# A change to a kernel

A Trainium2 kernel in raw Bass. Each change is traced through the code before it is run; then its result is given, and at the end why.

## The inputs

From the reference program:

~~~python
D_MODEL = 2048
BATCH = 1
SEQ = 256
DEPTH = 1
GRID_W = 64
CTX_LEN = 256
N_MIXERS = 3
N_LAYERS_A = (DEPTH + 2) // N_MIXERS
N_LAYERS_B = (DEPTH + 1) // N_MIXERS
N_LAYERS_C = DEPTH // N_MIXERS
NORM_EPS = 1e-6
ROPE_THETA = 10000.0
SSM_D_INNER = 2 * D_MODEL
SSM_HEAD_DIM = 64
SSM_HEADS = SSM_D_INNER // SSM_HEAD_DIM
SSM_STATE = 128
SSM_GROUPS = 8
SSM_CONV = 3
SSM_CHUNK = 128
SSM_CONV_DIM = SSM_D_INNER + 2 * SSM_GROUPS * SSM_STATE
SSM_IN_DIM = SSM_D_INNER + SSM_CONV_DIM + 2 * SSM_HEADS
HEAD_DIM = 128
WIN_HEADS = D_MODEL // HEAD_DIM
WIN_KV_HEADS = 4
WINDOW = 128
BLOCK = 128
DIFF_HEADS = D_MODEL // (2 * HEAD_DIM)
MOE_GROUPS = 4
MOE_EXPERTS_PER_GROUP = 8
MOE_EXPERTS = MOE_GROUPS * MOE_EXPERTS_PER_GROUP
MOE_TOP_K = 2
MOE_D_FF = D_MODEL // 4
MOE_BLOCK = 128
F32 = jnp.float32
kernel_name = "hybrid_ssd_swa_diffattn_hmoe_dit"
~~~

The reference program's inputs, by name, type and shape:

~~~text
x: float32 [1, 256, 2048]
c: float32 [1, 2048]
ctx: float32 [1, 256, 2048]
c_ctx: float32 [2048]
ada_w: float32 [1, 2048, 12288]
ada_b: float32 [1, 12288]
norm_g: float32 [1, 2, 2048]
ssm_w_in: float32 [1, 2048, 10368]
ssm_conv_w: float32 [1, 3, 6144]
ssm_conv_b: float32 [1, 6144]
ssm_a_log: float32 [1, 2, 64]
ssm_dt_bias: float32 [1, 2, 64]
ssm_d: float32 [1, 64]
ssm_norm_g: float32 [1, 4096]
ssm_w_out: float32 [1, 4096, 2048]
win_w_qkv: float32 [0, 2048, 3072]
win_q_g: float32 [0, 128]
win_k_g: float32 [0, 128]
win_sinks: float32 [0, 16]
win_w_out: float32 [0, 2048, 2048]
diff_w_qkv: float32 [0, 2048, 6144]
diff_q_g: float32 [0, 128]
diff_k_g: float32 [0, 128]
diff_lam: float32 [0, 4, 128]
diff_subln_g: float32 [0, 256]
diff_w_out: float32 [0, 2048, 2048]
moe_w_group: float32 [1, 2048, 4]
moe_b_group: float32 [1, 4]
moe_w_expert: float32 [1, 2048, 32]
moe_b_expert: float32 [1, 32]
moe_w_gate: float32 [1, 32, 2048, 512]
moe_w_up: float32 [1, 32, 2048, 512]
moe_w_down: float32 [1, 32, 512, 2048]
~~~

## The kernel

This version passes the check below. Parts that the changes do not touch are left out, as marked.

~~~python
from contextlib import ExitStack
import numpy as np
import concourse.bass as bass
from concourse import mybir
F32 = mybir.dt.float32
F32R = mybir.dt.float32r
I32 = mybir.dt.int32
U32 = mybir.dt.uint32
ALU = mybir.AluOpType
ACT = mybir.ActivationFunctionType
AX_X = mybir.AxisListType.X
P = 128
# ... lines 13 to 30 left out
SLOTS = 64
def build(nc, t):
    D = t["x"].shape[2]
    L = t["x"].shape[1]
    LC = t["ctx"].shape[1]
    T = L + LC
    KC = D // P
    TT = L // P
    DI = t["ssm_norm_g"].shape[1]
    IC = DI // P
    HEADS = t["ssm_d"].shape[1]
# ... lines 42 to 47 left out
    FF = t["moe_w_gate"].shape[3]
    FC = FF // P
    ROWS = 2 * L
    RPAD = ROWS + SLOTS
# ... lines 52 to 73 left out
    QW = KC // 2
    NQ = 2
    DW = FC // 2
    NT = 2 * NQ + DW
# ... lines 78 to 93 left out
    with ExitStack() as ctx:
        def sb(name, shape, dt=F32):
            return ctx.enter_context(nc.sbuf_tensor(name, shape, dt))
        def sem(name):
            return ctx.enter_context(nc.semaphore(name))
        ident = sb("ident", [P, P])
        ones = sb("ones", [P, P])
        tri_up = sb("tri_up", [P, P])
        tri_lo = sb("tri_lo", [P, P])
# ... lines 103 to 129 left out
        def at(name, kb, shape, dt=F32):
            size = int(np.prod(shape[1:])) * 4
            assert kb * KB + size <= ARENA, name
            return nc.alloc_sbuf_tensor_at(name, shape, dt, offset=base + int(kb * KB))
# ... lines 134 to 167 left out
        yh = at("yh", 32, [P, IC, L], F32R)
        yl = at("yl", 0, [P, IC, L], F32R)
        ysq = at("ysq", 152, [P, 2, L])
        a2c = arow[:, 0:ADA2]
        a2row = arow[0:ADA2, P:2 * P]
        gate_b = at("gate_b", 164, [P, D])
        shift_c, scale_c = a2c[:, KC:2 * KC], a2c[:, 2 * KC:3 * KC]
        scale_p = at("scale_p", 190.75, [P, KC])
        shift_p = at("shift_p", 190.875, [P, KC])
        rprod = at("rprod", 161, [P, KC, NG + NE])
        rsum = at("rsum", 163.5, [P, NG + NE])
        rstdB = at("rstdB", 191, [P, TT, P])
        rrow = at("rrow", 44, [P, ROWS])
        x1 = at("x1", 136, [P, TT, D])
        xg2 = at("xg2", 120, [P, TT, D])
        sqr1 = at("sqr1", 154, [P, 1536])
        x1T = at("x1T", 172, [P, KC, L])
        rw = at("rw", 188, [P, KC, NG + NE])
        rbias = at("rbias", 190.5, [P, NG + NE])
        iota_r = at("iota_r", 194, [P, RPAD])
        strict = at("strict", 193, [P, P])
        iota_e = at("iota_e", 51, [P, NE])
        iota_g = at("iota_g", 51.25, [P, NE])
        rt = at("rt", 48, [P, TT, 11, NE])
        pick = at("pick", 186, [P, TT, 3, NE])
        rs = at("rs", 184, [P, 16, NE])
        ridx = at("ridx", 187, [P, TT, 2, 8], U32)
        onehot = at("onehot", 32, [P, TT, ROWS], F32R)
        x1h = [at(f"x1h{i}", kb, [P, D], F32R) for i, kb in enumerate((36, 120))]
        x1l = at("x1l", 16, [P, TT, D], F32R)
        tokdiag = at("tokdiag", 36, [P, TT, 4, P])
        tokrow = at("tokrow", 40, [P, 4, L])
        xgT = at("xgT", 52, [P, KC, RPAD])
        wt = [at(f"wt{j}", kb, [P, 2 * D]) for j, kb in enumerate((88, 104, 152, 168, 120, 0))]
        osb = at("osb", 16, [P, 2, 512])
        gate5_h = at("gate5_h", 24, [P, 2, 512])
        xe = at("xe", 44, [P, KC, SLOTS])
        gsb = at("gsb", 28, [P, FF])
        gTb = at("gTb", 184, [P, L])
        wpair = at("wpair", 185, [P, 2, L])
        slot = at("slot", 193.5, [P, P])
        itab = at("itab", 188, [1, 6 * TAB], I32)
# ... lines 210 to 217 stand in the diff
        cum_d = nc.dram_tensor("cum_d", (P, L), F32, kind="Internal").ap()
        yh_d = nc.dram_tensor("yh_d", (DI, L), F32, kind="Internal").ap()
        yl_d = nc.dram_tensor("yl_d", (DI, L), F32, kind="Internal").ap()
        mod_d = nc.dram_tensor("mod_d", (ADA2, P), F32, kind="Internal").ap()
        s_pack = sem("s_pack")
        s_small = sem("s_small")
        s_x = [sem(f"s_xin{i}") for i in range(2)]
        s_fr = [sem(f"s_fr{i}") for i in range(6)]
        s_const = sem("s_const")
        s_raw = [sem(f"s_raw{i}") for i in range(RAW)]
        s_ptr = sem("s_ptr")
        s_cvec = sem("s_cvec")
        s_ssq = sem("s_ssq")
        s_mean = sem("s_mean")
        s_rms = sem("s_rms")
        s_rstd = sem("s_rstd")
        s_xn = sem("s_xn")
        s_xt = sem("s_xt")
        s_xteV = sem("s_xteV")
        s_xteA = sem("s_xteA")
        s_ada = [sem(f"s_adaq{i}") for i in range(4)]
        s_bT = sem("s_bT")
        s_h = sem("s_h")
        s_hh = sem("s_hh")
        s_hl = sem("s_hl")
        s_hi = sem("s_hi")
        s_lo = sem("s_lo")
        s_win = sem("s_win")
        s_wh = sem("s_wh")
        s_kfree = sem("s_kfree")
        s_drain = sem("s_drain")
        s_cvA = sem("s_cvA")
        s_cvB = sem("s_cvB")
        s_th = sem("s_th")
        s_prod = sem("s_prod")
        s_T = sem("s_T")
        s_Tev = sem("s_Tev")
        s_dx = sem("s_dx")
        s_dtx = sem("s_dtx")
        s_dabs = sem("s_dabs")
        s_dexp = sem("s_dexp")
# ... lines 259 to 285 left out
        s_xTV = sem("s_xTV")
        s_x1h = sem("s_x1h")
        s_x1l = sem("s_x1l")
        s_xgM = sem("s_xgM")
        s_yout = sem("s_yout")
        s_yst = [sem(f"s_yst{i}") for i in range(2)]
        s_a1e = sem("s_a1e")
        s_a1T = sem("s_a1T")
        s_azero = sem("s_azero")
        s_asum = sem("s_asum")
        s_aadd = sem("s_aadd")
        s_ads = sem("s_ads")
        s_yld = [sem(f"s_yld{i}") for i in range(GROUPS)]
        s_ysq = sem("s_ysq")
        s_yss = sem("s_yss")
        s_yt = sem("s_yt")
        s_ysum = sem("s_ysum")
        s_a2 = sem("s_a2")
        s_a2T = sem("s_a2T")
        s_a2r = sem("s_a2r")
        s_mod = sem("s_mod")
        s_modb = sem("s_modb")
        s_xres = sem("s_xres")
        s_x1a = sem("s_x1a")
        s_x1 = sem("s_x1")
        s_logit = sem("s_logit")
        s_gmax = sem("s_gmax")
        s_gexp = sem("s_gexp")
        s_ediff = sem("s_ediff")
        s_eexp = sem("s_eexp")
        s_pick = sem("s_pick")
        s_rank = sem("s_rank")
        s_tabc = sem("s_tabc")
        s_tabr = sem("s_tabr")
        s_place = sem("s_place")
        s_rwl = sem("s_rwl")
        s_iota = sem("s_iota")
        s_xg = sem("s_xg")
        s_xgA = sem("s_xgA")
        s_tab = sem("s_tab")
        s_v = sem("s_v")
# ... lines 327 to 332 stand in the diff
        s_gs = sem("s_gs")
        s_hd = sem("s_hd")
        s_dn = [sem(f"s_dn{h}") for h in range(2)]
        s_diag = sem("s_diag")
        s_tbl = sem("s_tbl")
        s_osb = sem("s_osb")
        s_gTb = sem("s_gTb")
        s_cm = [sem(f"s_cm{h}") for h in range(2)]
        s_acc2 = sem("s_acc2")
        s_g5 = sem("s_g5")
        s_out = [sem(f"s_out{i}") for i in range(2)]
        block = ctx.enter_context(nc.Block())
        def a_view(slot):
            return raw[:, slot, :].rearrange("p (k n) -> p k n", k=4)
        def w_view(ring, slot):
            return ring[:, slot, :].rearrange("p (k n) -> p k n", k=KC)
        def front_tile(pos):
            j = FSLOT[pos]
            return raw[:, j, :] if j < RAW else fr[j - RAW][:, :]
        def front_sem(pos):
            j = FSLOT[pos]
            return s_raw[j] if j < RAW else s_fr[j - RAW]
        def raw_of(pos):
            return pos % RAW
        def raw_count(idx3, pos):
            return 16 * (idx3 + pos // RAW + 1)
        POS = {x: i for i, x in enumerate(LOADS)}
        def group_raw(g):
            return PRE // RAW + (len(LOADS) // RAW) * g
        @block.sync
        def _(sp):
            def front_load(pos):
                if pos == DT_POS:
                    src = w_in[:, :, DT0:DT0 + P]
                    dst = front_tile(pos).rearrange("p (k n) -> p k n", k=KC)
                else:
                    a = pos - (pos > DT_POS)
                    src = ada_tile(A1_ORDER[a // 4], a % 4)
                    dst = front_tile(pos).rearrange("p (k n) -> p k n", k=4)
                sp.dma_start(dst, src).then_inc(front_sem(pos), 16)
            def front_free(pos):
# ... lines 374 to 390 left out
            def slot_free(g, pos, first):
                if pos >= RAW:
                    (kind, n), bg = LOADS[pos - RAW], g
                elif not first:
# ... lines 395 to 402 left out
            def group_loads(g, first=False):
                for pos, (kind, n) in enumerate(LOADS):
                    if first and pos == 0:
                        continue
                    slot_free(g, pos, first)
# ... lines 408 to 414 left out
            group_loads(0, first=True)
# ... lines 416 to 423 left out
            for i, (nb, q) in enumerate(OTILES):
# ... lines 425 to 447 left out
                if i == OLAST[1] + 2:
                    sp.dma_start(x1[:, :, :], t["x"][0].rearrange("(t p) d -> p t d", p=P)).then_inc(s_xres, 16)
# ... lines 450 to 454 left out
            def up_gate(e, j):
                src, q = (w_gate, w_up)[j % 2], j // 2
                sp.dma_start(wt[j][:, :].rearrange("p (c n) -> p c n", c=QW),
                             src[e, :, QW * q:QW * q + QW, :].rearrange("o p c n -> (o p) c n")).then_inc(s_wt[j], 16)
            def down(e, w):
                sp.dma_start(wt[2 * NQ + w][:, :].rearrange("p (f n) -> p f n", f=2),
                             w_down[e, :, 2 * w:2 * w + 2, :].rearrange("o p f n -> (o p) f n")).then_inc(s_wt[2 * NQ + w], 16)
            sp.wait_ge(s_win, M_END)
            for j in range(2 * NQ):
# ... lines 464 to 473 left out
            for h in range(2):
                sp.dma_start(gate5_h[SLOTS * h:SLOTS * h + SLOTS, :, :],
                             mod_d[3 * KC:4 * KC, :].rearrange("(c h a) p -> h c (a p)", c=2, h=2)[h].partition_broadcast(SLOTS)).then_inc(s_g5, 16)
# ... lines 477 to 479 left out
            with sp.Fori(1, nrun) as r:
                e = sp.value_load(itab[0:1, bass.ds(r, 1)], min_val=0, max_val=NE - 1)
                last = sp.value_load(itab[0:1, bass.ds(r + 3 * TAB, 1)], min_val=0, max_val=TAB)
                for j in range(2 * NQ):
                    sp.wait_ge(s_gu[j % 2], last * NQ + (j // 2 + 1))
                    up_gate(bass.ds(e, 1), j)
                for w in range(DW):
                    for h in range(2):
                        sp.wait_ge(s_dn[h], last * FC + (2 * w + 2))
                    down(bass.ds(e, 1), w)
            for q in range(4 * TT):
                nb, tt = q % 4, q // 4
                sp.wait_ge(s_acc2, nblk * (4 * TT) + (4 + q + 1))
                sp.dma_start(t["out"][0, tt * P:(tt + 1) * P, nb * 512:nb * 512 + 512], x1[:, tt, nb * 512:nb * 512 + 512]).then_inc(s_out[q % 2], 16)
# ... lines 494 to 496 left out
        def _(pool):
            pool.memset(ident[:, :], 0.0).then_inc(s_const, 1)
# ... lines 499 to 502 left out
            pool.affine_select(out=ident[:, :], in_=ident[:, :], compare_op=ALU.not_equal, fill=1.0, base=0,
# ... lines 504 to 506 left out
            pool.affine_select(out=tri_lo[:, :], in_=ones[:, :], compare_op=ALU.is_ge, fill=0.0, base=0,
# ... lines 508 to 510 left out
            for i in range(2):
                rows = slice(HEADS * i, HEADS * (i + 1))
                pool.dma_start(cum_d[rows, :], dtw[rows, 6, 0:L]).then_inc(s_yst[i], 16)
# ... lines 514 to 570 left out
            pool.tensor_tensor(x1l[:, 1, :], x1[:, 1, :], x1h[1][:, :].bitcast(F32), ALU.subtract).then_inc(s_x1l, 1)
            pool.memset(xgT[:, :, ROWS:RPAD], 0.0).then_inc(s_iota, 1)
        @block.scalar
        def _(act):
# ... lines 575 to 600 left out
            for tt in (0, 2):
                act.activation(xrows[:, tt, :], xrows[:, tt, :], ACT.Copy, scale=rstd[:, tt:tt + 1]).then_inc(s_xn, 1)
            for k in range(1, KC, 2):
                act.wait_ge(s_xt, k + 1)
                act.activation(xnT[:, k, :], banks[k % 2][:, :], ACT.Copy).then_inc(s_xteA, 1)
            def round_rows(j):
                for k in range(4 * j, 4 * j + 4):
                    act.wait_ge(s_h, 2 * k + 2)
                    act.activation(hTh[:, k, :], xnT[:, k, :], ACT.Copy).then_inc(s_hh, 1)
            def conv_hi(g, n):
# ... lines 611 to 615 left out
                act.activation(whi[:, (n + 1) % 2, :], raw[:, raw_of(pos), :], ACT.Copy).then_inc(s_hi, 1)
# ... lines 617 to 619 left out
            act.activation(whi[:, 0, :], front_tile(DT_POS), ACT.Copy).then_inc(s_hi, 1)
# ... lines 621 to 652 left out
            def out_hi(i):
# ... lines 654 to 658 left out
                for j in range(4):
                    last = act.activation(whi[:, m % 2, 512 * j:512 * j + 512], raw[:, raw_of(OUT0 + i), 512 * j:512 * j + 512], ACT.Copy,
                                          scale=ngcol[:, 4 * q + j:4 * q + j + 1])
                last.then_inc(s_hi, 1)
            def turn_store(g, n):
                i = TURN_AT[n]
                act.wait_ge(s_T, NTURN * g + (i + 1))
                if n == 0:
                    act.activation(btok[:, :, :], TURN[:, 0:2 * P].rearrange("p (t n) -> p t n", t=2), ACT.Copy).then_inc(s_Tev, 1)
                else:
                    c = CHUNKS[n][1]
                    act.activation(xtok[:, :, P * c:P * c + P], TURN[:, :].rearrange("p (t n) -> p t n", t=4), ACT.Copy).then_inc(s_Tev, 1)
# ... lines 671 to 679 left out
            def steps(g, w, ssd):
                s = g - 1
                for n in range(NCH):
# ... lines 683 to 711 left out
                    if ssd and n == 2:
                        act.wait_ge(s_st, s + 1)
                        act.activation(st[:, 0, :], STK[0][:, :], ACT.Copy)
                        act.activation(st[:, 1, :], STK[1][:, :], ACT.Copy).then_inc(s_stev, 1)
                    if w and n in (2, 4, 7):
                        turn_store(g, {2: 0, 4: 2, 7: 5}[n])
            steps(0, True, False)
            with act.Fori(1, GROUPS - 1) as g:
                steps(g, True, True)
            steps(GROUPS - 1, True, True)
            steps(GROUPS, False, True)
            def square(c0, c1, out, count):
                for tt in range(TT):
                    act.wait_ge(s_x1, count + (tt if c0 else 0))
                    act.wait_ge(s_ssq, 4 + tt + (2 if c0 else 0))
                    act.activation(sqr1[:, 0:c1 - c0], x1[:, tt, c0:c1], ACT.Square, accum_out=ssq[:, out + tt:out + tt + 1]).then_inc(s_ssq, 1)
            for i in range(NCH + 1, NOT):
                out_hi(i)
                if i == OLAST[2] + 2:
                    act.wait_ge(s_mean, 2)
                    act.activation(rms[:, 4:6], ssq[:, 0:2], ACT.Sqrt).then_inc(s_rms, 1)
            for nb in range(3):
                for h in range(2):
                    act.wait_ge(s_xT, 2 * nb + h + 1)
                    act.activation(x1T[:, 4 * nb + 2 * h:4 * nb + 2 * h + 2, :], banks[2 * nb + h][:, :].rearrange("p (k t) -> p k t", k=2),
                                   ACT.Copy).then_inc(s_xTA, 1)
            square(0, 1536, 2, 6)
            square(1536, 2048, 6, 7)
            act.wait_ge(s_mean, 4)
            act.activation(rms[:, 6:8], ssq[:, 4:6], ACT.Sqrt).then_inc(s_rms, 1)
            for tt in range(TT):
                act.activation(x1h[1 - tt][:, :], x1[:, 1 - tt, :], ACT.Copy).then_inc(s_x1h, 1)
            for tt in range(TT):
                act.wait_ge(s_gmax, tt + 1)
                act.activation(rt[:, tt, 3, 0:NG], rt[:, tt, 0, 0:NG], ACT.Exp, bias=rt[:, tt, 2, 8:9],
                               accum_out=rt[:, tt, 3, 8:9]).then_inc(s_gexp, 1)
            for tt in range(TT):
                act.wait_ge(s_ediff, tt + 1)
                act.activation(rt[:, tt, 3, 10:11], rt[:, tt, 3, 9:10], ACT.Exp).then_inc(s_eexp, 1)
            for k in range(KC):
                act.wait_ge(s_xgM, k + 2)
                act.activation(xgT[:, k, 0:ROWS], xgT[:, k, 0:ROWS], ACT.Identity, bias=shift_p[:, k:k + 1]).then_inc(s_xgA, 1)
# ... lines 754 to 765 stand in the diff
        @block.vector
        def _(dve):
            chained = [0]
            def ch(ins):
                chained[0] += 1
                ins.then_inc(s_v, 1)
                dve.wait_ge(s_v, chained[0])
            dve.wait_ge(s_ptr, 1)
            ch(dve.tensor_copy(packs[:, :, :].rearrange("p a b -> p (a b)"), banks[3][:, 0:3 * P]))
            dve.tensor_scalar(tapc[:, 0:2, :], packs[:, 1, 0:96].rearrange("p (a b) -> p a b", a=2), 0.5, None, ALU.mult)
            dve.tensor_scalar(tapc[:, 2:4, :], packs[:, 2, 0:96].rearrange("p (a b) -> p a b", a=2), 0.5, None, ALU.mult)
            dve.tensor_scalar(cvec[:, :, :], packs[:, 0, 96:128].rearrange("p (s k) -> p k s", s=2), 0.5, None,
                              ALU.mult).then_inc(s_cvec, 1)
            dve.wait_ge(s_cvec, 2)
            ch(dve.scalar_tensor_tensor(cvec[:, :, :], cth[:, :, :], 1.0, cvec[:, :, :], ALU.add, ALU.mult))
            dve.wait_ge(s_const, 7)
            dve.tensor_copy(cpad[:, :, 0:2], cvec[:, :, :]).then_inc(s_cvec, 1)
            dve.tensor_reduce(sel[:, :], ident[:, :].rearrange("p (i s) -> p s i", s=32)[:, 0:2, :], AX_X, ALU.add).then_inc(s_cvec, 1)
            dve.wait_ge(s_small, 48)
            for h in range(2):
                dve.tensor_copy(dcol[64 * h:64 * h + 64, :], drow[64 * h:64 * h + 64, h:HEADS:2])
            dve.wait_ge(s_ssq, 4)
            dve.tensor_scalar(ssq[:, 4:8], ssq[:, 0:4], 1.0 / D, EPS, ALU.mult, ALU.add).then_inc(s_mean, 1)
            dve.wait_ge(s_rms, 1)
            dve.reciprocal(rstd[:, 0:4], rms[:, 0:4]).then_inc(s_rstd, 1)
            dve.wait_ge(s_rstd, 1)
            for tt in (1, 3):
                dve.tensor_scalar(xrows[:, tt, :], xrows[:, tt, :], rstd[:, tt:tt + 1], None, ALU.mult).then_inc(s_xn, 1)
            def ada_rows(n):
                blk = A1_ORDER[n]
                for i in range(4):
                    dve.wait_ge(s_ada[i], 4 * n + 4)
                if n >= 2:
                    dve.wait_ge(s_a1T, n - 1)
                dve.tensor_copy(a1rows[:, n % 2, :], banks[5 + n % 2][:, :]).then_inc(s_a1e, 1)
            def modulated(j):
                lo_a, hi_a = 4 * j, KC + 4 * j
                dve.wait_ge(s_a1T, 2 * j + 2)
                for a in (lo_a, hi_a):
                    ch(dve.tensor_tensor(adac[:, a:a + 4, :], ADAK[:, 2 * a:2 * a + 8].rearrange("p (a s) -> p a s", s=2),
                                         adab[:, a:a + 4].unsqueeze(2).broadcast_to([P, 4, 2]), ALU.add))
# ... lines 807 to 831 left out
            def out_lo(i):
# ... lines 833 to 836 left out
                for j in range(4):
                    cols = slice(512 * j, 512 * j + 512)
                    last = dve.scalar_tensor_tensor(wlo[:, m % 2, cols], raw[:, raw_of(OUT0 + i), cols], ngcol[:, 4 * q + j:4 * q + j + 1],
                                                    whi[:, m % 2, cols].bitcast(F32), ALU.mult, ALU.subtract)
# ... lines 841 to 929 left out
            def masked(g):
# ... lines 931 to 935 left out
                dve.tensor_tensor(cbm[:, 1, 0:P], c0[:, 0:P], tri_lo[:, :], ALU.mult)
                dve.tensor_copy(cbm[:, 1, P:2 * P], c1[:, 0:P])
                dve.tensor_tensor(cbm[:, 1, 2 * P:WC], c1[:, P:L], tri_lo[:, :], ALU.mult).then_inc(s_cbm, 1)
            def drain(g, n):
                kind = CHUNKS[n][0]
                slot, bank = n % 2, banks[(n + 1) % 2]
                if kind == "z":
                    dve.wait_ge(s_win, NCH * g + (n + 2))
                    dve.wait_ge(s_prod, NCH * g + (n - 1))
                    dve.tensor_scalar(cv[:, slot, 0:L], bank[:, 0:L], 0.5, None, ALU.mult).then_inc(s_drain, 1)
# ... lines 946 to 948 left out
                u = bank[:, 0:q * L].rearrange("p (q t) -> p q t", q=q)
# ... lines 950 to 1068 left out
                        ada_columns(g, 1)
                    if ssd and w and n == 1:
                        weights(s, 0)
                    if w and n == 1:
                        conv_lo(g, 3)
                    if w and not ssd and n == 0:
                        ada_sum(g, 0)
                    if w and n in ADA_AFTER:
                        ada_sum(g, ADA_AFTER[n])
            def ada_sum(g, j):
                pos = POS[("a", j)]
                dve.wait_ge(s_raw[raw_of(pos)], raw_count(group_raw(g), pos))
                tile = a_view(raw_of(pos))
                if j % 4 == 0 and not (isinstance(g, int) and g == 0 and j == 0):
                    dve.wait_ge(s_asum, 2 * g + j // 4)
                for i in range(4):
                    column = cvec[:, 4 * (j % 4) + i, 0:1]
                    if j % 4 == 0 and i == 0:
                        dve.tensor_scalar(arow[:, :], tile[:, i, :], column, None, ALU.mult).then_inc(s_aadd, 1)
                    else:
                        dve.wait_ge(s_aadd, NADD * g + (4 * j + i))
                        dve.scalar_tensor_tensor(arow[:, :], tile[:, i, :], column, arow[:, :], ALU.mult, ALU.add).then_inc(s_aadd, 1)
            def ada_columns(g, j):
                dve.wait_ge(s_asum, 2 * g + (j + 1))
                col = packs[:, 0, bass.ds(GROUPS * g + (ADA1 + 4 * j), 4)]
                dve.tensor_tensor(col, ADAC[:, 8 * j:8 * j + 8:2], col, ALU.add).then_inc(s_ads, 1)
            dve.wait_ge(s_const, 6)
            steps(0, True, False)
            with dve.Fori(1, GROUPS - 1) as g:
                steps(g, True, True)
            steps(GROUPS - 1, True, True)
            steps(GROUPS, False, True)
            def leave(nb):
                dve.wait_ge(s_win, M_OUT + OLAST[nb] + 1)
                for tt in range(TT):
                    dve.tensor_tensor(xg2[:, tt, 512 * nb:512 * nb + 512], banks[2 * nb + tt][:, :], gate_b[:, 512 * nb:512 * nb + 512],
                                      ALU.mult).then_inc(s_x1a, 1)
            def residual(nb):
                cols = slice(512 * nb, 512 * nb + 512)
                dve.wait_ge(s_x1a, 2 * nb + 2)
                for tt in range(TT):
# ... lines 1110 to 1115 stand in the diff
                dve.tensor_tensor(rw[:, :, :], rw[:, :, :], scale_c.unsqueeze(2).broadcast_to([P, KC, NG + NE]), ALU.mult).then_inc(s_rprep, 1)
            for i in range(NCH, NOT):
                out_lo(i)
                if i == OLAST[0] + 2:
                    dve.wait_ge(s_modb, 48)
                for nb in range(3):
                    if i == OLAST[nb] + 2:
                        leave(nb)
                if i == OLAST[1] + 7:
                    routing_weights()
                if i == OLAST[2] + 2:
                    dve.wait_ge(s_yt, 1)
                    dve.tensor_scalar(ssq[:, 0:2], banks[0][:, 0:2], 1.0 / DI, EPS, ALU.mult, ALU.add).then_inc(s_mean, 1)
                    dve.wait_ge(s_yt, 2)
                    dve.tensor_tensor(rbias[:, :], rbias[:, :], banks[1][:, 0:NG + NE], ALU.add).then_inc(s_rprep, 1)
                if i == OLAST[2] + 3:
                    dve.wait_ge(s_rms, 2)
                    dve.reciprocal(rstd[:, 4:6], rms[:, 4:6]).then_inc(s_rstd, 1)
                    dve.wait_ge(s_rstd, 2)
                    dve.wait_ge(s_xres, 16)
                if OLAST[2] + 3 <= i < OLAST[2] + 6:
                    residual(i - OLAST[2] - 3)
            leave(3)
            residual(3)
            for h in range(2):
                dve.wait_ge(s_xT, 7 + h)
                dve.tensor_copy(x1T[:, 12 + 2 * h:14 + 2 * h, :], banks[h][:, :].rearrange("p (k t) -> p k t", k=2)).then_inc(s_xTV, 1)
            dve.wait_ge(s_ssq, 8)
            dve.tensor_tensor(ssq[:, 4:6], ssq[:, 2:4], ssq[:, 6:8], ALU.add).then_inc(s_mean, 1)
            dve.wait_ge(s_mean, 3)
            dve.tensor_scalar(ssq[:, 4:6], ssq[:, 4:6], 1.0 / D, EPS, ALU.mult, ALU.add).then_inc(s_mean, 1)
            dve.wait_ge(s_rms, 3)
            dve.reciprocal(rstd[:, 6:8], rms[:, 6:8]).then_inc(s_rstd, 1)
            dve.wait_ge(s_rstd, 3)
            for tt in range(TT):
                dve.tensor_scalar(rstdB[:, tt, :], ones[:, :], rstd[:, 6 + tt:7 + tt], None, ALU.mult).then_inc(s_rstd, 1)
            def inc(ins):
                chained[0] += 1
                ins.then_inc(s_v, 1)
            def done():
                dve.wait_ge(s_v, chained[0])
# ... lines 1157 to 1209 left out
            dve.tensor_tensor(x1l[:, 0, :], x1[:, 0, :], x1h[0][:, :].bitcast(F32), ALU.subtract).then_inc(s_x1l, 1)
# ... lines 1211 to 1232 left out
            for q in range(1, L // SLOTS):
                ch(dve.scalar_tensor_tensor(rs[:, NB, :], rs[:, CNT, :], float(q * SLOTS), rs[:, NB, :], ALU.is_gt, ALU.add))
# ... lines 1235 to 1242 left out
            inc(dve.scalar_tensor_tensor(rs[:, OFF, :], rs[:, BBEG, :], -float(SLOTS), rs[:, START, :], ALU.mult, ALU.add))
# ... lines 1244 to 1261 left out
            ch(dve.scalar_tensor_tensor(rs[:, COL, 1:2], pidx[:, 0:1], float(SLOTS), rs[:, COL, 3:4], ALU.mult, ALU.add))
            ch(dve.tensor_scalar(rs[:, COL, 1:2], rs[:, COL, 1:2], float(ROWS), None, ALU.min))
            dve.tensor_copy(rs[:, COL, 2:3], rs[:, BEND, NE - 1:NE]).then_inc(s_tabc, 1)
            dve.wait_ge(s_xg, 1)
            dve.tensor_copy(rrow[:, :], banks[1][:, :]).then_inc(s_xgM, 1)
            dve.wait_ge(s_xgM, 1)
            for k in range(KC):
                dve.wait_ge(s_xg, k + 2)
                dve.scalar_tensor_tensor(xgT[:, k, 0:ROWS], banks[4 + k % 4][:, :], scale_p[:, k:k + 1], rrow[:, :],
                                         ALU.mult, ALU.mult).then_inc(s_xgM, 1)
                if k == 11:
                    dve.wait_ge(s_tabr, 1)
                    dve.tensor_copy(itab[0:1, :], banks[3][0:1, 0:6 * TAB]).then_inc(s_tab, 1)
            for tt in range(TT):
                dve.wait_ge(s_gexp, tt + 1)
                dve.wait_ge(s_eexp, tt + 1)
                r = rt[:, tt, 3, 10:11]
                ch(dve.scalar_tensor_tensor(rt[:, tt, 10, 0:1], r, 1.0, rt[:, tt, 3, 8:9], ALU.add, ALU.mult))
                ch(dve.reciprocal(rt[:, tt, 10, 1:2], rt[:, tt, 10, 0:1]))
                ch(dve.tensor_tensor(rt[:, tt, 10, 2:3], rt[:, tt, 10, 1:2], r, ALU.mult))
            dve.wait_ge(s_xgA, KC)
            dve.wait_ge(s_iota, 5)
            dve.wait_ge(s_tab, 1)
            nblk = dve.value_load(itab[0:1, 2 * TAB:2 * TAB + 1], min_val=2, max_val=TAB)
            def rows_of(start):
                dve.tensor_copy(xe[:, :, :], xgT[:, :, bass.ds(start, SLOTS)]).then_inc(s_xe, 1)
            for tt in range(TT):
                for i, v in enumerate((rt[:, tt, 6, 8:9], rt[:, tt, 6, 9:10], rt[:, tt, 10, 1:2], rt[:, tt, 10, 2:3])):
                    ch(dve.tensor_scalar(tokdiag[:, tt, i, :], ident[:, :], v, None, ALU.mult))
            ch(dve.tensor_scalar(blkdiag[:, 0, :], ident[:, :], rs[:, COL, 1:2], None, ALU.mult))
            dve.tensor_scalar(blkdiag[:, 1, :], ident[:, :], rs[:, COL, 4:5], None, ALU.mult).then_inc(s_diag, 1)
            ch(dve.tensor_scalar(pslot[:, 0:1], pidx[:, 0:1], float(SLOTS), None, ALU.is_ge))
            ch(dve.scalar_tensor_tensor(pslot[:, 1:2], pslot[:, 0:1], -float(SLOTS), pidx[:, 0:1], ALU.mult, ALU.add))
            def tables():
                dve.wait_ge(s_tbl, 1)
                for tt in range(TT):
                    ch(dve.tensor_copy(tokrow[:, :, P * tt:P * tt + P], banks[(1, 3)[tt]][:, :].rearrange("p (i n) -> p i n", i=4)))
                ch(dve.tensor_scalar(slot[:, :], banks[6][:, 0:P], pslot[:, 1:2], None, ALU.add))
                ch(dve.tensor_tensor(wpair[:, 0, 0:P], slot[:, :], banks[6][:, P:2 * P], ALU.is_lt))
                ch(dve.scalar_tensor_tensor(slot[:, :], slot[:, :], 1.0, wpair[:, 0, 0:P], ALU.add, ALU.mult))
                ch(dve.tensor_scalar(slot[:, :], slot[:, :], -1.0, None, ALU.add))
            def add_rows(b, tt):
# ... lines 1304 to 1320 stand in the diff
                    add_rows(b, 1)
                for h in range(2):
                    dve.wait_ge(s_gu[h], b * NQ + NQ)
                rows_of(after)
                dve.scalar_tensor_tensor(wpair[:, :, :], tokrow[:, 0:2, :], slot[:, bass.ds(b, 1)], tokrow[:, 2:4, :],
                                         ALU.is_equal, ALU.mult).then_inc(s_gTb, 1)
                dve.wait_ge(s_gTb, 2 * b + 1)
                dve.tensor_tensor(gTb[:, :], wpair[:, 0, :], wpair[:, 1, :], ALU.add).then_inc(s_gTb, 1)
                for h in range(2):
                    dve.wait_ge(s_dn[h], b * FC + FC)
                if first:
                    dve.wait_ge(s_g5, 32)
                for c in range(2):
                    dve.tensor_tensor(osb[:, c, :], banks[4 + c][:, :], gate5_h[:, c, :], ALU.mult).then_inc(s_osb, 1)
            dve.sem_inc(s_acc2, 12)
            expert(0)
            with dve.Fori(1, nblk) as b:
                expert(b)
            add_rows(nblk, 0)
            add_rows(nblk, 1)
        @block.tensor
        def _(pe):
            pe.wait_ge(s_const, 6)
            pe.wait_ge(s_pack, 16 * SMALL)
            for i in range(3):
                last = pe.transpose(banks[3][:, P * i:P * i + P], prow[:, i, :], ident[:, :])
            last.then_inc(s_ptr, 1)
            def ada_block(n):
                if n >= 2:
                    pe.wait_ge(s_a1e, n - 1)
                for q in range(4):
                    a = 4 * n + q
                    pos = a + (a >= DT_POS)
                    pe.wait_ge(front_sem(pos), 16 * (FNTH[pos] + 1))
                    for i in range(4):
                        k = 4 * q + i
                        pe.matmul(banks[5 + n % 2][32 * i:32 * i + 32, :], cpad[:, k, :], front_tile(pos)[:, 512 * i:512 * i + 512],
                                  start=(q == 0), stop=(q == 3), tile_position=(0, 32 * i)).then_inc(s_ada[i], 1)
            def ada_turn(n):
                blk = A1_ORDER[n]
                pe.wait_ge(s_a1e, n + 1)
# ... lines 1362 to 1382 left out
            for k in range(KC):
                if k >= 2:
                    pe.wait_ge(s_xteV if k % 2 == 0 else s_xteA, k // 2)
                for tt in range(4):
                    last = pe.transpose(banks[k % 2][:, P * tt:P * tt + P], xrows[:, tt, P * k:P * k + P], ident[:, :])
# ... lines 1388 to 1407 left out
            def project(bank, slot, width, inc, m):
                final = isinstance(m, int) and m == M_OUT - 1
                wh, wl = w_view(whi, slot), w_view(wlo, slot)
                for k in range(KC):
                    pe.matmul(bank[:, 0:width], wh[:, k, :], hTh[:, k, 0:width], start=(k == 0), stop=False)
                    last = pe.matmul(bank[:, 0:width], wh[:, k, :], hTl[:, k, 0:width], start=False, stop=False)
# ... lines 1414 to 1417 left out
                for k in range(KC):
                    last = pe.matmul(bank[:, 0:width], wl[:, k, :], hTh[:, k, 0:width], start=False, stop=(k == KC - 1))
# ... lines 1420 to 1422 left out
            def dt_turn():
                pe.wait_ge(s_dec, 1)
                for i, (q, a) in enumerate(((4, 0), (4, P), (6, 0), (6, P))):
                    pe.transpose(banks[4][:, P * i:P * i + P], dtw[:, q, a:a + P], ident[:, :])
                for i in range(2):
                    last = pe.transpose(banks[5][:, P * i:P * i + P], dtw[:, 7, P * i:P * i + P], ident[:, :])
                last.then_inc(s_dtT, 1)
            def turn(g, n):
# ... lines 1431 to 1438 left out
                for q, a in tiles:
                    last = pe.transpose(TURN[:, P * q:P * q + P], slx[:, n % 2, a:a + P], ident[:, :])
# ... lines 1441 to 1509 left out
            def steps(g, w, ssd):
                s = g - 1
                for n in range(NCH):
# ... lines 1513 to 1516 left out
                    if not w and n == 2:
                        pe.wait_ge(s_a2, 2)
                        pe.transpose(ADAK[0:ADA2, 0:P], a2c, ident[:, :]).then_inc(s_a2T, 1)
# ... lines 1520 to 1547 left out
            def turn_x1(nb, bank):
                for h in range(2):
                    for i in range(2):
                        k = 4 * nb + 2 * h + i
                        for tt in range(TT):
                            last = pe.transpose(banks[bank + h][:, L * i + P * tt:L * i + P * tt + P], x1[:, tt, P * k:P * k + P], ident[:, :])
# ... lines 1554 to 1579 left out
            pe.wait_ge(s_rprep, 2)
            logits(0, 6)
            pe.wait_ge(s_x1, 8)
            turn_x1(3, 0)
            logits(6, 12)
            pe.wait_ge(s_xTV, 2)
            logits(12, KC)
            def keep_running(count):
                for _ in range(count):
                    pe.matmul(banks[0][:, :], ident[:, :], x1[:, 0, 0:512], start=True, stop=True)
            keep_running(7)
            pe.wait_ge(s_pick, TT)
            pe.wait_ge(s_iota, 4)
            for tt in range(TT):
                pe.matmul(banks[2][:, 0:NE], ones[:, :], pick[:, tt, 2, :], start=(tt == 0), stop=(tt == 1))
            pe.matmul(banks[2][:, NE:2 * NE], strict[:, :], pick[:, 0, 2, :], start=True, stop=True)
            pe.matmul(banks[2][:, 2 * NE:3 * NE], ones[:, :], pick[:, 0, 2, :], start=True, stop=False)
            pe.matmul(banks[2][:, 2 * NE:3 * NE], strict[:, :], pick[:, 1, 2, :], start=False, stop=True).then_inc(s_rank, 1)
            keep_running(4)
            pe.wait_ge(s_place, TT)
            pe.wait_ge(s_rstd, 3 + TT)
            for tt in range(TT):
                last = pe.matmul(banks[1][:, :], rstdB[:, tt, :], onehot[:, tt, :].bitcast(F32), start=(tt == 0), stop=(tt == TT - 1))
            last.then_inc(s_xg, 1)
            pe.wait_ge(s_x1l, TT)
            for k in range(KC):
                if k >= 4:
                    pe.wait_ge(s_xgM, k - 2)
                for tt in range(TT):
                    pe.matmul(banks[4 + k % 4][:, :], x1h[tt][:, k:D:KC], onehot[:, tt, :], start=(tt == 0), stop=False)
                    last = pe.matmul(banks[4 + k % 4][:, :], x1l[:, tt, k:D:KC], onehot[:, tt, :], start=False, stop=(tt == TT - 1))
                last.then_inc(s_xg, 1)
                if k == 7:
                    pe.wait_ge(s_tabc, 1)
                    for i, col in enumerate((0, 1, 2, 5, 6, 7)):
                        last = pe.matmul(banks[3][0:1, TAB * i:TAB * i + TAB], rs[:, 7, col:col + 1], ident[:, 0:TAB], start=True, stop=True)
                    last.then_inc(s_tabr, 1)
            pe.wait_ge(s_tab, 1)
            nblk = pe.value_load(itab[0:1, 2 * TAB:2 * TAB + 1], min_val=2, max_val=TAB)
            def combine(b, tt):
                pe.wait_ge(s_gTb, b * 2)
# ... lines 1621 to 1629 stand in the diff
                    run = 0
                    pe.wait_ge(s_xgA, KC)
                    rows = xgT[:, :, 0:SLOTS]
                else:
# ... lines 1634 to 1649 stand in the diff
                        pe.matmul(banks[(1, 3)[tt]][:, :], ones[:, :], tokdiag[:, tt, :, :].rearrange("p i n -> p (i n)"), start=True, stop=True)
# ... lines 1651 to 1660 stand in the diff
                if not first:
                    pe.wait_ge(s_osb, b * 2)
                for f in range(FC):
                    pe.wait_ge(s_wt[2 * NQ + f // 2], run * 16 + 16)
                    for nb in range(4):
                        h = nb % 2
                        last = pe.matmul(banks[4 + nb // 2][SLOTS * h:SLOTS * h + SLOTS, :], hdn[:, f, :], wt[2 * NQ + f // 2][:, D * (f % 2) + 512 * nb:D * (f % 2) + 512 * nb + 512],
                                         start=(f == 0), stop=(f == FC - 1))
                        if nb >= 2:
                            last.then_inc(s_dn[h], 1)
            for h in range(2):
                pe.sem_inc(s_cm[h], 2 * TT)
            expert(0)
            with pe.Fori(1, nblk) as b:
                expert(b)
            for tt in range(TT):
                combine(nblk, tt)
_USED = ["x", "c", "ctx", "c_ctx", "ada_w", "ada_b", "norm_g", "ssm_w_in", "ssm_conv_w", "ssm_conv_b", "ssm_a_log",
         "ssm_dt_bias", "ssm_d", "ssm_norm_g", "ssm_w_out", "moe_w_group", "moe_b_group", "moe_w_expert", "moe_b_expert",
         "moe_w_gate", "moe_w_up", "moe_w_down"]
def kernel(**inputs):
    import numpy as _np
    import concourse.bacc as _bacc
    from concourse import mybir as _mybir
    from concourse.bass_utils import run_bass_kernel_spmd as _run
    nc = _bacc.Bacc("TRN2", target_bir_lowering=False, num_devices=1)
    arrays, t = {}, {}
    for name in _USED:
        a = _np.ascontiguousarray(inputs[name])
        arrays[f"in_{name}"] = a
        t[name] = nc.dram_tensor(f"in_{name}", a.shape, _mybir.dt.from_np(a.dtype), kind="ExternalInput").ap()
    shape = _np.shape(inputs["x"])
    t["out"] = nc.dram_tensor("out_0", shape, _mybir.dt.float32, kind="ExternalOutput").ap()
    build(nc, t)
    r = _run(nc, [arrays], core_ids=[0])
    return r.results[0]["out_0"]
~~~

## The check

Each version is built for the chip and then run in the instruction-level simulator with its race detector on. The run must end, and the outputs must be finite and agree with the reference within bounds. A version can fail by a data race, a semaphore race, a deadlock, NaN or inf, wrong values, a read of memory that it has not written, or a refusal by the build. The simulator fills memory that was never written with NaN and refuses most reads of bytes that still belong to an earlier tile. The race detector takes semaphore waits and drains, with what follows from them, as order. Queue order serves between TensorE's matmuls and transposes, except in the row-tile case below; on another engine it does not order a compute instruction's write after an earlier compute instruction's read, whatever the distance. It also counts as data races, when nothing orders them, two engines on one PSUM bank and 32-partition quadrant, reads included; two matmuls from different row tiles of one tiling mode into one bank and quadrant; and two Pool instructions in which different Q7 cores both read or both write the same 16 partitions, the cores being counted from each operand's start partition. A wait on an engine's compute instruction covers its earlier compute instructions. Most reads of SBUF or PSUM bytes last written under another tensor's name are refused, padding included.

## Change 1, to the kernel above

~~~diff
--- before.py
+++ after.py
@@ -210,8 +210,10 @@
         hdn = at("hdn", 190, [P, FC, SLOTS])
         blkdiag = at("blkdiag", 191, [P, 2, P])
         gtanh = at("gtanh", 191, [P, FC, SLOTS])
+        twin = tri_lo[:, 0:SLOTS]
         gsil = at("gsil", 192, [P, FC, SLOTS])
         banks = [ctx.enter_context(nc.psum_tensor(f"bank{i}", [P, 512], F32)) for i in range(8)]
+        GATE_UP, SUMS = (banks[0], banks[7]), (banks[1], banks[3], banks[6])
         TURN, CBK, STK = banks[3], banks[4], [banks[5], banks[4]]
         ADAK = banks[2]
         ADAC = banks[2][:, 0:16]
@@ -327,6 +329,7 @@
         s_wt = [sem(f"s_wt{j}") for j in range(NT)]
         s_gu = [sem(f"s_gu{h}") for h in range(2)]
         s_xe = sem("s_xe")
+        s_twin = sem("s_twin")
         s_gc = sem("s_gc")
         s_gt = sem("s_gt")
         s_th2 = sem("s_th2")
@@ -754,12 +757,14 @@
             act.wait_ge(s_tab, 1)
             nblk = act.value_load(itab[0:1, 2 * TAB:2 * TAB + 1], min_val=2, max_val=TAB)
             def expert(b):
-                for h in range(2):
-                    act.wait_ge(s_gu[h], b * NQ + NQ)
-                act.activation(gsb[:, :], banks[0][:, :], ACT.Copy).then_inc(s_gc, 1)
-                act.wait_ge(s_gt, b + 1)
-                act.activation(gtanh[:, :, :], banks[2][:, :].rearrange("p (f h n) -> p f h n", f=FC, h=2)[:, :, 0, :],
+                act.wait_ge(s_gu[0], b * NQ + NQ)
+                act.activation(gsb[:, :], GATE_UP[0][:, :], ACT.Copy).then_inc(s_gc, 1)
+                act.wait_ge(s_gt, 2 * b + 1)
+                act.activation(gtanh[:, :, :], banks[2][:, 0:FC * SLOTS].rearrange("p (f n) -> p f n", f=FC),
                                ACT.Tanh, scale=0.5).then_inc(s_th2, 1)
+                act.wait_ge(s_gu[1], b * NQ + NQ)
+                act.activation(gsb[:, :], GATE_UP[1][:, :], ACT.Copy).then_inc(s_gc, 1)
+                act.wait_ge(s_gt, 2 * b + 2)
             expert(0)
             with act.Fori(1, nblk) as b:
                 expert(b)
@@ -1110,6 +1115,7 @@
                     dve.scalar_tensor_tensor(x1[:, tt, cols], xg2[:, tt, cols], rstd[:, 4 + tt:5 + tt], x1[:, tt, cols],
                                              ALU.mult, ALU.add).then_inc(s_x1, 1)
             def routing_weights():
+                dve.tensor_tensor(twin, ident[:, 0:SLOTS], ident[:, SLOTS:P], ALU.add).then_inc(s_twin, 1)
                 dve.wait_ge(s_rwl, 64)
                 ch(dve.tensor_tensor(rprod[:, :, :], rw[:, :, :], shift_c.unsqueeze(2).broadcast_to([P, KC, NG + NE]), ALU.mult))
                 dve.tensor_reduce(rsum[:, :], rprod[:, :, :].rearrange("p k n -> p n k"), AX_X, ALU.add).then_inc(s_rprep, 1)
@@ -1304,17 +1310,18 @@
                 for nb in range(4):
                     cols = slice(512 * nb, 512 * nb + 512)
                     dve.wait_ge(s_cm[nb % 2], b * (2 * TT) + (2 * tt + nb // 2 + 1))
-                    dve.tensor_tensor(x1[:, tt, cols], x1[:, tt, cols], banks[(1, 3, 6, 7)[nb]][:, :], ALU.add).then_inc(s_acc2, 1)
+                    dve.tensor_tensor(x1[:, tt, cols], x1[:, tt, cols], SUMS[(4 * tt + nb) % 3][:, :], ALU.add).then_inc(s_acc2, 1)
             def expert(b):
-                both = banks[2][:, :].rearrange("p (f h n) -> p f h n", f=FC, h=2)
+                both = banks[2][:, :].rearrange("p (h f n) -> p h f n", h=2, f=FC)
                 first = isinstance(b, int)
                 after = dve.value_load(itab[0:1, bass.ds(b + (TAB + 1), 1)], min_val=0, max_val=ROWS)
+                dve.wait_ge(s_th2, b + 1)
+                dve.scalar_tensor_tensor(gsil[:, :, :], gtanh[:, :, :], 1.0, both[:, 0, :, :], ALU.add, ALU.mult).then_inc(s_gs, 1)
                 if not first:
                     add_rows(b, 0)
-                dve.wait_ge(s_th2, b + 1)
-                dve.scalar_tensor_tensor(gsil[:, :, :], gtanh[:, :, :], 1.0, both[:, :, 0, :], ALU.add, ALU.mult).then_inc(s_gs, 1)
                 dve.wait_ge(s_gs, b + 1)
-                dve.scalar_tensor_tensor(hdn[:, :, :], gsil[:, :, :], 0.5, both[:, :, 1, :], ALU.mult, ALU.mult).then_inc(s_hd, 1)
+                dve.wait_ge(s_gt, 2 * b + 2)
+                dve.scalar_tensor_tensor(hdn[:, :, :], gsil[:, :, :], 0.5, both[:, 1, :, :], ALU.mult, ALU.mult).then_inc(s_hd, 1)
                 if first:
                     tables()
                 else:
@@ -1621,9 +1628,15 @@
                 pe.wait_ge(s_osb, b * 2)
                 for nb in range(4):
                     rows = slice(SLOTS * (nb % 2), SLOTS * (nb % 2) + SLOTS)
-                    pe.wait_ge(s_acc2, b * (4 * TT) + (4 * tt + nb + 1))
-                    pe.matmul(banks[(1, 3, 6, 7)[nb]][:, :], gTb[rows, P * tt:P * tt + P], osb[rows, nb // 2, :],
+                    pe.wait_ge(s_acc2, b * (4 * TT) + (4 + max(0, 4 * tt + nb - 2)))
+                    pe.matmul(SUMS[(4 * tt + nb) % 3][:, :], gTb[rows, P * tt:P * tt + P], osb[rows, nb // 2, :],
                               start=True, stop=True).then_inc(s_cm[nb % 2], 1)
+            def turned(b, h):
+                pe.wait_ge(s_gc, 2 * b + h + 1)
+                for f in range(FC):
+                    at_f = SLOTS * (FC * h + f)
+                    last = pe.matmul(banks[2][:, at_f:at_f + SLOTS], gsb[:, P * f:P * f + P], twin, start=True, stop=True)
+                last.then_inc(s_gt, 1)
             def expert(b):
                 first = isinstance(b, int)
                 if first:
@@ -1634,16 +1647,19 @@
                     run = pe.value_load(itab[0:1, bass.ds(b + 4 * TAB, 1)], min_val=0, max_val=NE - 1)
                     pe.wait_ge(s_xe, b)
                     rows = xe
-                for q in range(NQ):
-                    pe.wait_ge(s_wt[2 * q], run * 16 + 16)
-                    pe.wait_ge(s_wt[2 * q + 1], run * 16 + 16)
+                for j in range(2 * NQ):
+                    q, h = j // 2, j % 2
+                    pe.wait_ge(s_wt[j], run * 16 + 16)
                     for i in range(QW):
                         k = QW * q + i
-                        for h in range(2):
-                            last = pe.matmul(banks[0][SLOTS * h:SLOTS * h + SLOTS, :], rows[:, k, :], wt[2 * q + h][:, FF * i:FF * i + FF],
-                                             start=(k == 0), stop=(k == KC - 1))
-                            if i == QW - 1:
-                                last.then_inc(s_gu[h], 1)
+                        c = k % 2
+                        last = pe.matmul(GATE_UP[h][SLOTS * c:SLOTS * c + SLOTS, :], rows[:, k, :], wt[j][:, FF * i:FF * i + FF],
+                                         start=(k < 2), stop=(k >= KC - 2))
+                        if j == 2 * NQ - 1 and i == QW // 2 - 1:
+                            if first:
+                                pe.wait_ge(s_twin, 1)
+                            turned(b, 0)
+                    last.then_inc(s_gu[h], 1)
                 if first:
                     pe.wait_ge(s_diag, 1)
                     for tt in range(TT):
@@ -1651,10 +1667,7 @@
                     pe.matmul(banks[6][:, 0:2 * P], ones[:, :], blkdiag[:, :, :].rearrange("p i n -> p (i n)"), start=True, stop=True).then_inc(s_tbl, 1)
                 else:
                     combine(b, 0)
-                pe.wait_ge(s_gc, b + 1)
-                for f in range(FC):
-                    last = pe.transpose(banks[2][:, P * f:P * f + P], gsb[:, P * f:P * f + P], ident[:, :])
-                last.then_inc(s_gt, 1)
+                turned(b, 1)
                 if not first:
                     combine(b, 1)
                 pe.wait_ge(s_hd, b + 1)
~~~

### Trace

1. Hunks in diff order.
   - Allocation: `twin` is a view of `tri_lo`, columns 0:64. `GATE_UP` names banks 0 and 7, `SUMS` names banks 1, 3 and 6.
   - Semaphores: `s_twin` is added.
   - Scalar `expert`: gate and up are copied separately into the one `gsb`. `s_gc` and `s_gt` count two per block, and tanh reads `banks[2][:, 0:256]`.
   - Vector `routing_weights`: `twin` is written from `ident`, incrementing `s_twin`.
   - Vector `add_rows`/`expert`: adds rotate over `SUMS`, `both` is half-major, `gsil` precedes `add_rows(b, 0)`, and `hdn` waits `s_gt` 2b+2.
   - Tensor `combine`: three banks with a new `s_acc2` threshold. `turned(b, h)` is added.
   - Tensor gate/up: j-order loop, the k parity selects the partition half, and `turned(b, 0)` sits inside j = 3.
   - Tensor tail: the four transposes and their `s_gc` wait become `turned(b, 1)`.

2. Is the arithmetic of gate/up right? KC = 16, QW = 8, FC = 4. `GATE_UP[h][64c:64c+64, :]` takes even k at c = 0 and odd k at c = 1, with `start=(k < 2)` and `stop=(k >= KC - 2)`, so each half holds its own group. They occupy different quadrants and share one row tile. `turned` multiplies `gsb` columns of block f, [128,128], by `twin`: out[m, n] = gsb[n, m] + gsb[n+64, m]. That sums the two parities. The gate lands in columns 0:256 and up in 256:512, as `both[:, 0]` and `both[:, 1]` expect. Values fit.

3. Are the weight releases still correct? The last matmul of each j increments `s_gu[h]`: j = 0 and 2 give `s_gu[0]` two, j = 1 and 3 give `s_gu[1]` two. SP waits `s_gu[j % 2]` at `last * NQ + (j // 2 + 1)`, which matches `wt[j]`. The `last` inside `turned` is local, so the outer increment stays on the i = 7 matmul.

4. `twin` overwrites part of `tri_lo`. The printed DVE readers are in `masked`, many waits earlier; other readers would be in omitted lines. The bytes keep the tensor's name, and PE waits `s_twin` 1 in the first block, ahead of any read of the view. Nothing printed contradicts it.

5. `SUMS` rotation: sum index q = 4tt + nb. Matmul q waits 8b + 4 + max(0, q - 2). For b = 1, q = 0..2 wait 12, the initial `sem_inc`; q = 3 waits 13, meaning the first add is done, and both use bank 1. q = 7 waits 17, meaning add 4 is done, and both use bank 3. For b = 2, q = 0 waits 20 = 12 + 8, all adds of the preceding round. Before b = 1 the table reads of banks 1, 3 and 6 precede the `osb` writes that `s_osb` 2 covers. The rotation holds.

6. Does a cycle of waits exist? In block b >= 1, PE at `combine(b, 0)` q = 3 needs the first DVE add, which follows `gsil`, which needs `s_th2`, which needs `s_gt` 2b+1 from `turned(b, 0)`, already issued. `combine(b, 1)` q = 7 needs add 4, after `hdn`, which needs `turned(b, 1)`, issued before it. No cycle appears, for b = 0 either.

7. Is `gsb` safe with one buffer? The up copy follows `act.wait_ge(s_gt, 2 * b + 1)`, hence the PE reads of gate. The next gate copy follows `s_gt` 2b+2. Bank 7 is rewritten only after PE has waited `s_gc` 2b+2. At b = 0, bank 7's earlier DVE reads end before `s_xgA` reaches KC.

8. Bank 2: `turned(b, 1)` writes columns 256:512 while columns 0:256 may still be read. Tanh is covered, because `s_gc` 2b+2 is on a later ACT instruction. The DVE read is `gsil`, from `both[:, 0, :, :]`. For b >= 1, `combine(b, 0)` waits at q = 3 for an add issued after `gsil`, and that covers it. For b = 0 `combine` is skipped: PE waits `s_diag` 1, issues three table matmuls, then `turned(0, 1)` waits `s_gc` 2. ACT's second copy waits only `s_gu[1]`, and `s_diag` precedes `gsil` on DVE. So no wait orders `gsil(0)` before the PE writes into bank 2, all quadrants. The Trainium skill's PSUM page says a different address in the same bank and quadrant still collides. This is an unordered pair.

9. The moved `turned(0, 0)` changes another order. `blkdiag` and `gtanh` both sit at 191 KiB, 1 KiB each: the same bytes. In the old order PE read `blkdiag` into bank 6 and only then did the transposes whose `s_gt` released tanh. Now `s_gt` reaches 1 from inside j = 3, before `pe.wait_ge(s_diag, 1)`. Does anything else hold tanh(0) back? ACT waits `s_gu[0]` 2 and `s_gt` 1; PE up to there has waited `s_tab`, `s_xgA`, `s_wt`, `s_twin` and `s_gc`. None comes from DVE after it writes `blkdiag`, which follows `s_xgA` and ends in `s_diag`. ACT's write of `gtanh` is therefore unordered with DVE's write of `blkdiag`, and with PE's later read of it.

10. What happens on the likely schedule? DVE's small table operations probably finish while PE runs 24 or more wide matmuls. Tanh(0) then lands on the bytes while PE still has half of the last up tile to do, so the `blkdiag` matmul would read `gtanh` bytes. That would also be a foreign-name read, but the unordered ACT write against DVE's earlier write comes first.

11. Later reuse: `gtanh(b+1)` follows `s_hd` b+1 through PE, covering `gsil(b)`. The `hdn` overwrite stays covered through the `s_gu` and down-projection waits on PE order. Nothing further is found.

12. Weighing: step 9's unordered pair exists on every run, in the first block, and shows as soon as tanh(0) writes. Step 8's bank 2 pair in the same block follows. The foreign-name read at `blkdiag` is a consequence of the first and comes after it. The forecast is a data race, with a refused read as the less likely label.

Verdict before the run: it fails with a data race (chance of passing: 4 in 100).

### Result

The version read memory that it had not written, or went out of bounds.

~~~text
RuntimeError: Attempt to read data for sbuf tensor blkdiag_134 (id: 116) accessed memory that's potentially conflicting with
  - gtanh_135 (line 133, 
~~~

## Trying a fix

Step 9 found this fault, and step 10 its refused read: `blkdiag_134` and `gtanh_135` are two of the names on 191 KiB; the message is cut after line 133. The table matmuls must precede the release of tanh(0). Step 8's `gsil(0)` pair on bank 2 needs its own wait.

~~~diff
--- before.py
+++ after.py
@@ -1659,11 +1659,12 @@
                             if first:
                                 pe.wait_ge(s_twin, 1)
+                                pe.wait_ge(s_diag, 1)
+                                for tt in range(TT):
+                                    pe.matmul(banks[(1, 3)[tt]][:, :], ones[:, :], tokdiag[:, tt, :, :].rearrange("p i n -> p (i n)"), start=True, stop=True)
+                                pe.matmul(banks[6][:, 0:2 * P], ones[:, :], blkdiag[:, :, :].rearrange("p i n -> p (i n)"), start=True, stop=True).then_inc(s_tbl, 1)
                             turned(b, 0)
                     last.then_inc(s_gu[h], 1)
                 if first:
-                    pe.wait_ge(s_diag, 1)
-                    for tt in range(TT):
-                        pe.matmul(banks[(1, 3)[tt]][:, :], ones[:, :], tokdiag[:, tt, :, :].rearrange("p i n -> p (i n)"), start=True, stop=True)
-                    pe.matmul(banks[6][:, 0:2 * P], ones[:, :], blkdiag[:, :, :].rearrange("p i n -> p (i n)"), start=True, stop=True).then_inc(s_tbl, 1)
+                    pe.wait_ge(s_gs, 1)
                 else:
                     combine(b, 0)
~~~

`s_gt` 1 now follows the PE read of `blkdiag`, and through `s_diag` its DVE write, so tanh(0) is ordered after both. `s_gs` 1 orders `gsil(0)` before `turned(0, 1)`. Neither wait closes a cycle: `s_diag` needs nothing from the expert blocks, and `gsil(0)` needs only `turned(0, 0)`. Banks 1, 3 and 6 are free once `s_tab` and `s_xgA` are waited. The remaining risk is a fault in left-out lines that the stop hid. Chance of passing: 88 in 100.

The patched version passed the check.

The pass agrees with the cause: with the table matmuls ahead of `turned(0, 0)`, the refused read is gone. It does not prove the `s_gs` wait alone, and the patched version was not run on a chip. The patch cures both pairs. In block 0 it puts `turned(0, 0)` and the last four up matmuls behind `s_diag` and the table matmuls, and `turned(0, 1)` behind `gsil(0)`; the first twelve up matmuls stay ahead of `s_diag`. An ACT wait on `s_tbl` before tanh(0) is another place, untried.

## Why change 1 failed

The rule comes from the check: most reads of bytes last written under another tensor's name are refused. In the kernel before the change, PE issued the table matmuls and then the transposes, and only their `s_gt` released tanh, so the wait on `s_gt` protected the read.

A chip could be harmed, depending on the order in which the unordered accesses land: tanh values could enter the block table that feeds `slot`, or, in the reverse order, `blkdiag` values could replace `gtanh`. This was not run on a chip.

The trace in hindsight. Steps 9 and 10 reached the cause. Step 12 ranked it wrongly: "with a refused read as the less likely label". Step 10 already predicted that the matmul "would read `gtanh` bytes", then assumed without support that the unordered ACT write "comes first" as the report; step 12 repeats this with "shows as soon as tanh(0) writes". The check states that such a read is refused, and four up matmuls and the two `tokdiag` matmuls still stood between `s_gt` and that read. The unordered ACT and DVE writes are real, but they were not what ended the run.

Step 8's second fault follows from the printed waits, though no run reported it: nothing ordered `gsil(0)`, reading bank 2, before `turned(0, 1)` wrote it. The patched version closes it with `pe.wait_ge(s_gs, 1)`. For b >= 1, the wait at q = 3 of `combine(b, 0)` already covers it, as step 8 says.

To carry over. When a release such as `s_gt` is moved earlier in an engine's stream, list every buffer that shares bytes with what it releases, and check that its last read is still ordered before the new write, by standing ahead of the release or by another wait. If the likely order puts a foreign-name write before that read, forecast the refused read.
